# A change to a kernel

A Trainium2 kernel in Tile. Each change is traced through the code before it is run; then its result is given, and at the end why.

## The inputs

From the reference program:

~~~python
D_MODEL = 1024
BATCH = 1
SEQ = 256
DEPTH = 2
N_HEADS = 8
HEAD_DIM = 128
D_ATTN = N_HEADS * HEAD_DIM
Q_BLOCK = 128
FORGET_BIAS = 2.0
D_RNN = D_MODEL
N_RNN_BLOCKS = 16
RNN_BLOCK = D_RNN // N_RNN_BLOCKS
CONV_WIDTH = 4
LRU_C = 8.0
D_FF = 2816
NORM_EPS = 1e-6
SPLIT_POINTS = (
    D_ATTN,
    2 * D_ATTN,
    3 * D_ATTN,
    3 * D_ATTN + N_HEADS,
    3 * D_ATTN + N_HEADS + D_RNN,
    3 * D_ATTN + N_HEADS + 2 * D_RNN,
    3 * D_ATTN + N_HEADS + 2 * D_RNN + D_MODEL,
)
N_IN = 3 * D_ATTN + N_HEADS + 2 * D_RNN + 2 * D_MODEL
kernel_name = "fox_rglru_macaron_hybrid"
_drawn_inputs = setup_inputs
def setup_inputs(seed: int = 0) -> dict:
    key = jax.random.key(seed)
    ks = jax.random.split(key, 24)
    L, D, F = DEPTH, D_MODEL, D_FF
    nrm = lambda k, shape, fan_in: jax.random.normal(k, shape, jnp.float32) * (fan_in ** -0.5)
    gain = lambda k, shape: 1.0 + 0.02 * jax.random.normal(k, shape, jnp.float32)
    bias = lambda k, shape: 0.02 * jax.random.normal(k, shape, jnp.float32)
    x = jax.random.normal(ks[0], (BATCH, SEQ, D), jnp.float32)
    b_in = bias(ks[6], (L, N_IN))
    b_in = b_in.at[:, SPLIT_POINTS[2]:SPLIT_POINTS[3]].add(FORGET_BIAS)
    u = jax.random.uniform(ks[15], (L, D_RNN), jnp.float32, 0.9, 0.999)
    lru_lambda = jnp.log(u) - jnp.log1p(-u)
    return {
        "x": x,
        "ffn1_norm": gain(ks[1], (L, D)),
        "ffn1_w_gate": nrm(ks[2], (L, D, F), D),
        "ffn1_w_up": nrm(ks[3], (L, D, F), D),
        "ffn1_w_down": nrm(ks[4], (L, F, D), F),
        "mix_norm": gain(ks[5], (L, D)),
        "w_in": nrm(ks[7], (L, D, N_IN), D),
        "b_in": b_in,
        "q_norm": gain(ks[8], (L, HEAD_DIM)),
        "k_norm": gain(ks[9], (L, HEAD_DIM)),
        "conv_w": nrm(ks[10], (L, CONV_WIDTH, D_RNN), CONV_WIDTH),
        "conv_b": bias(ks[11], (L, D_RNN)),
        "lru_w_a": nrm(ks[12], (L, N_RNN_BLOCKS, RNN_BLOCK, RNN_BLOCK), RNN_BLOCK),
        "lru_b_a": bias(ks[13], (L, D_RNN)),
        "lru_w_x": nrm(ks[14], (L, N_RNN_BLOCKS, RNN_BLOCK, RNN_BLOCK), RNN_BLOCK),
        "lru_b_x": bias(ks[16], (L, D_RNN)),
        "lru_lambda": lru_lambda,
        "w_o_attn": nrm(ks[17], (L, D_ATTN, D), D_ATTN),
        "w_o_rnn": nrm(ks[18], (L, D_RNN, D), D_RNN),
        "w_out": nrm(ks[19], (L, D, D), D),
        "ffn2_norm": gain(ks[20], (L, D)),
        "ffn2_w_gate": nrm(ks[21], (L, D, F), D),
        "ffn2_w_up": nrm(ks[22], (L, D, F), D),
        "ffn2_w_down": nrm(ks[23], (L, F, D), F),
    }
def setup_inputs(seed=0):
    import zlib
    import numpy as np
    out = dict(_drawn_inputs(seed))
    spreads = {}
    factors = {'ffn1_norm': 4.309,
     'mix_norm': 4.306,
     'q_norm': 8.0,
     'k_norm': 8.0,
     'conv_b': 2.833,
     'lru_b_a': 8.0,
     'lru_b_x': 8.0,
     'ffn2_norm': 5.256}
    for name, (base, spread) in spreads.items():
        noise = np.random.default_rng([zlib.crc32(name.encode()), seed]).standard_normal(out[name].shape)
        drawn = base * np.exp(spread * noise) if base else spread * noise
        out[name] = __import__('jax').numpy.asarray(drawn.astype(out[name].dtype))
    for name, factor in factors.items():
        out[name] = (out[name] * factor).astype(out[name].dtype)
    return out
~~~

## The kernel

This version passes the check below. Parts that the changes do not touch are left out, as marked.

~~~python
import heapq
import math
import numpy as np
import concourse.bass as bass
import concourse.bacc as bacc
import concourse.tile as tile
from concourse import mybir
from concourse.bass_utils import run_bass_kernel_spmd
F32 = mybir.dt.float32
F32R = mybir.dt.float32r
AF = mybir.ActivationFunctionType
ALU = mybir.AluOpType
AX = mybir.AxisListType
L, S, D, F, H, HD = 2, 256, 1024, 2816, 8, 128
NG = F // 256
EPS = 1e-6
N_IN = 7176
OFF = {"q": 0, "k": 1024, "v": 2048, "f": 3072, "xr": 3080, "gr": 4104, "gA": 5128, "gR": 6152}
# ... lines 19 to 26 stand in the diff
    __slots__ = ("half", "fn", "done")
    def __init__(self, half, fn, done=()):
        self.half, self.fn, self.done = half, fn, list(done)
class Trunk:
    def __init__(self, ctx, tc, ws, x, xT, prm, wf, wbd, b_in, out):
        self.tc, self.nc = tc, tc.nc
        self.ws, self.x_in, self.xT_in, self.prm, self.wf, self.wbd, self.b_in, self.out = (
            ws, x, xT, prm, wf, wbd, b_in, out)
        pool = lambda name, **k: ctx.enter_context(tc.tile_pool(name=name, **k))
        self.const = pool("const", bufs=1)
        self.sb = pool("sb", bufs=1)
        self.ps = pool("ps", bufs=1, space=bass.MemoryType.PSUM)
# ... lines 39 to 94 stand in the diff
    def run(self):
        steps = self.steps
        first, last = {}, {}
# ... lines 98 to 113 stand in the diff
                    self.load_piece(loaded)
                    loaded += 1
                self.split_half(j)
            self.resume_due(s)
# ... lines 118 to 125 stand in the diff
        self.xl = self.t([128, 8, 256], "xl", 1, F32R)
    def rstd(self, ss, n, mean_of):
        r = self.t([128, 8], "rst", 12)[:, :n]
        self.nc.vector.tensor_scalar(r, ss, 1.0 / mean_of, EPS, op0=ALU.mult, op1=ALU.add)
# ... lines 130 to 142 stand in the diff
        cols = slice(t * 128, (t + 1) * 128)
# ... lines 144 to 194 stand in the diff
                                pattern=[[1, 128]], channel_multiplier=-1)
        ones = c.tile([128, 128], F32, name="ones")
        nc.gpsimd.memset(ones, 1.0)
        self.tri = c.tile([128, 128], F32R, name="tri_r")
# ... lines 199 to 206 stand in the diff
        nc.vector.tensor_scalar(sp, lam, -1.0, 0.0, op0=ALU.mult, op1=ALU.max)
# ... lines 208 to 215 stand in the diff
        tmp = lambda: self.t([128, 16], "tiny", 8)[:, :n].rearrange("p (a b) -> p a b", a=shape[1])
        a, e, d, s, z, q = (tmp() for _ in range(6))
        nc.vector.scalar_tensor_tensor(a, y, -1.0, y, op0=ALU.mult, op1=ALU.max)
        nc.scalar.activation(e, a, AF.Exp, scale=-1.0)
        nc.vector.tensor_scalar(d, e, 2.0, None, op0=ALU.add)
# ... lines 221 to 223 left out
        nc.vector.tensor_scalar(q, z, 1.0 / 15, None, op0=ALU.mult)
        for j in range(6, 0, -1):
            nc.vector.scalar_tensor_tensor(q, q, 1.0 / (2 * j + 1), z, op0=ALU.add, op1=ALU.mult)
        nc.vector.scalar_tensor_tensor(q, q, 1.0, s, op0=ALU.add, op1=ALU.mult)
        nc.vector.tensor_scalar(q, q, 2.0, None, op0=ALU.mult)
# ... lines 229 to 235 stand in the diff
            banks = {}
            def step(h, t):
                def fn(wh, wl):
                    if h == 0:
                        banks[t] = self.gu()
                    for kk in range(2):
# ... lines 242 to 270 stand in the diff
                down_steps([g - 1])
        down_steps([NG - 2, NG - 1])
    def glu(self, g, t, banks, st):
        nc = self.nc
        bank, r = banks[t], self.r[t]
# ... lines 276 to 296 stand in the diff
            if last:
                nc.sync.dma_start(out=self.out[t, :, w], in_=self.x[:, t, w])
        if last:
            return
        yield 2
        nl, nxt = (l, "mix") if name == "ffn1" else (l + 1, "ffn1")
# ... lines 303 to 316 stand in the diff
                    if h == 0:
                        banks[t] = self.gu()
                    for kk in range(2):
                        k, w = 2 * h + kk, slice(kk * 512, (kk + 1) * 512)
                        self.mm3(banks[t], *lhs(k, t), wh[:, w], wl[:, w], k == 0, k == 7)
                return Step(j + h, fn, [done(t, banks)] if h == 3 else [])
            order = [(h, t) for t in range(2) for h in range(4)] if tfirst else [(h, t) for h in range(4) for t in range(2)]
# ... lines 324 to 333 stand in the diff
        m_lhs = lambda k, t: (M["mh"][:, k, c(t)], M["ml"][:, k, c(t)])
        for n in range(2):
            group(y_lhs, lambda t, b, n=n: self.on_ya(M, n, t, b))
        for n in range(2):
# ... lines 338 to 380 stand in the diff
        mm(pt[:, 8:16], self.ones, fh[:, 0], start=True, stop=False)
        mm(pt[:, 8:16], self.ones, fl[:, 0], start=False, stop=False)
        mm(pt[:, 8:16], self.tri, fh[:, 1], start=False, stop=False)
        mm(pt[:, 8:16], self.tri, fl[:, 1], start=False, stop=True)
        nc.vector.tensor_copy(self.cpad[:, 0:16], pt[:, 0:16])
# ... lines 386 to 448 stand in the diff
        qh, ql, kh, kl = M["q", 0, n], M["q", 1, n], M["k", 0, n], M["k", 1, n]
        cb, cc = M["cb"], M["c"]
        dp = self.t([128, 384], "dp", 2)
        nc.vector.tensor_scalar(dp[:, 0:128], cb[:, 0, h], cc[:, h:h + 1], None, op0=ALU.subtract)
        nc.vector.tensor_scalar(dp[:, 128:384].rearrange("p (a b) -> p a b", a=2), cb[:, :, h], cc[:, 8 + h:9 + h], None,
                                op0=ALU.subtract)
# ... lines 455 to 461 stand in the diff
        nm = self.t([128, 2], "nm", 3)
        sm = self.t([128, 2], "sm", 3)
        blocks = (slice(0, 128), slice(128, 384))
        for i, b in enumerate(blocks):
# ... lines 466 to 621 stand in the diff
        self.transpose_x(t, n, M["p"][:, P_G["ffn2"]:P_G["ffn2"] + 8])
        if n == 1:
# ... lines 624 to 630 stand in the diff
            self.ffn(l, "ffn2")
# ... lines 632 to 634 left out
def _ffn_pieces(wg, wu, wd):
    gu = np.concatenate([wg.reshape(D, NG, 256), wu.reshape(D, NG, 256)], axis=2)
    gu = gu.reshape(2, 4, 128, NG, 512).transpose(3, 0, 2, 1, 4).reshape(NG, 2, 128, 2048)
    dn = wd.reshape(NG, 2, 128, D).transpose(0, 2, 1, 3).reshape(NG, 128, 2048)
    out = []
    for g in range(NG):
        out.append(gu[g])
        if 1 <= g < NG - 1:
            out.append(dn[g - 1:g])
    out.append(dn[NG - 2:])
    return out
def _weights(a):
    out = []
    for l in range(L):
        out += _ffn_pieces(a["ffn1_w_gate"][l], a["ffn1_w_up"][l], a["ffn1_w_down"][l])
        for nm, n in PROJ:
            out.append(_block(a["w_in"][l][:, OFF[nm]:OFF[nm] + 1024], n))
        for nm in ("w_o_attn", "w_o_rnn", "w_out"):
            out += [_block(a[nm][l], n) for n in range(2)]
        out += _ffn_pieces(a["ffn2_w_gate"][l], a["ffn2_w_up"][l], a["ffn2_w_down"][l])
# ... lines 655 to 665 stand in the diff
    for g, nm in enumerate(("lru_w_a", "lru_w_x")):
        w = a[nm].reshape(L, 2, 4, 2, 64, 64)
        for i in range(2):
            out[:, :, i, :, :, g, i, :] = w[:, :, :, i].transpose(0, 1, 3, 2, 4)
    return out.reshape(L, 2, 128, 4, 2, 128)
def kernel(**inputs):
    from contextlib import ExitStack
    a = {k: np.asarray(v) for k, v in inputs.items()}
    x = a["x"].reshape(S, D)
    arrays = {
        "ws": _weights(a),
        "x": x.reshape(2, 128, D),
        "xT": x.reshape(S, 8, 128).transpose(2, 1, 0),
        "prm": _params(a),
        "wf": a["w_in"][:, :, OFF["f"]:OFF["f"] + 8].reshape(L, 8, 128, 8).transpose(0, 2, 1, 3),
        "wbd": _block_diagonal(a),
        "b_in": a["b_in"],
# ... lines 683 to 685 left out
    args = [nc.dram_tensor(k, v.shape, mybir.dt.from_np(v.dtype), kind="ExternalInput").ap() for k, v in arrays.items()]
    out = nc.dram_tensor("out", (2, 128, D), F32, kind="ExternalOutput").ap()
# ... lines 688 to 690 left out
    return r.results[0]["out"].reshape(1, S, D)
~~~

## The check

Each version is built for the chip and then run in the instruction-level simulator with its race detector on. The run must end, and the outputs must be finite and agree with the reference within bounds. A version can fail by a data race, a semaphore race, a deadlock, NaN or inf, wrong values, a read of memory that it has not written, or a refusal by the build. The simulator fills memory that was never written with NaN and refuses most reads of bytes that still belong to an earlier tile. Tile gives a tile its slot at its first write; tiles of one tag take their slots in the order in which the code first writes them, while other ready work may be reordered; a deadlock over slots is found when the kernel is built.

## Change 1, to the kernel above

~~~diff
--- before.py
+++ after.py
@@ -19,8 +19,9 @@
 PROJ = [("xr", 0), ("xr", 1), ("q", 0), ("k", 0), ("v", 0), ("q", 1), ("k", 1), ("v", 1),
         ("gr", 0), ("gr", 1), ("gA", 0), ("gA", 1), ("gR", 0), ("gR", 1)]
 P_G = {"ffn1": 0, "mix": 8, "ffn2": 16}
-P_QN, P_KN, P_CW, P_CB, P_BA, P_BX, P_LAM, P_BXR, P_BGR, NP_ = 24, 25, 26, 58, 66, 74, 82, 90, 98, 106
+P_QN, P_KN, P_CW, P_CB, P_BA, P_BX, P_LAM, NP_ = 24, 25, 26, 58, 66, 74, 82, 90
 LEAD = 5
+WARM = 12
 def f32(ap):
     return ap.bitcast(F32)
 class Step:
@@ -39,56 +40,63 @@
         self.dram = pool("dram", bufs=1, space=bass.MemoryType.DRAM)
         ctx.enter_context(tc.manual_schedule())
         self.steps, self.heap, self.seq = [], [], 0
-        self.n_pieces = 0
+        self.n_pieces = self.n_gu = self.n_tmp = 0
         self.now = 0
-        self.hl = {}
+        self.hl, self.r, self.lo_on_pool = {}, {}, set()
     def t(self, shape, tag, bufs, dt=F32):
         return self.sb.tile(shape, dt, tag=tag, name=tag, bufs=bufs)
-    def acc(self):
-        return self.ps.tile([128, 512], F32, tag="acc", name="acc", bufs=4)
+    def slot(self, n, shape, dt=F32):
+        tl = self.t([128, 1036], f"R{n}", 1, dt)[:, :math.prod(shape)]
+        if len(shape) == 1:
+            return tl
+        names = "abcd"[:len(shape)]
+        return tl.rearrange(f"p ({' '.join(names)}) -> p {' '.join(names)}", **dict(zip(names, shape)))
+    def bank(self, b):
+        return self.ps.tile([128, 512], F32, tag=f"B{b}", name=f"B{b}", bufs=1)
     def gu(self):
-        return self.ps.tile([128, 512], F32, tag="gu", name="gu", bufs=3)
-    def tp(self):
-        return self.ps.tile([128, 512], F32, tag="T", name="T", bufs=1)
-    def rn(self, shape, dt=F32):
-        return self.t(shape, "rn", 8, dt)
-    def s2(self, shape, dt=F32):
-        return self.t(shape, "s2", 4, dt)
+        self.n_gu += 1
+        return self.bank(4 + self.n_gu % 3)
+    def tmp(self):
+        self.n_tmp += 1
+        return self.bank((7, 0, 1, 2, 3)[self.n_tmp % 5])
+    def s2(self, shape):
+        return self.t(shape, "s2", 4)
     def mm3(self, out, ah, al, bh, bl, start, stop):
         mm = self.nc.tensor.matmul
         mm(out, ah, bh, start=start, stop=False)
         mm(out, ah, bl, start=False, stop=False)
         mm(out, al, bh, start=False, stop=stop)
-    def split(self, hi, lo, src):
+    def split(self, hi, lo, src, pool=False):
         self.nc.scalar.copy(hi, src)
-        self.nc.vector.tensor_sub(lo, src, f32(hi))
+        (self.nc.gpsimd if pool else self.nc.vector).tensor_sub(lo, src, f32(hi))
+    def advance(self, gen):
+        try:
+            n = next(gen)
+        except StopIteration:
+            return
+        self.spawn(gen, self.now + n)
     def spawn(self, gen, at):
         self.seq += 1
         heapq.heappush(self.heap, (at, self.seq, gen))
+    def until(self, step):
+        return max(1, step - self.now)
     def resume_due(self, s):
         while self.heap and self.heap[0][0] <= s:
             at, _, gen = heapq.heappop(self.heap)
-            self.now = max(at, s) if s < 10 ** 9 else at
-            try:
-                n = next(gen)
-            except StopIteration:
-                continue
-            self.spawn(gen, self.now + n)
+            self.now = min(at, s) if s >= 10 ** 9 else s
+            self.advance(gen)
     def piece(self):
         self.n_pieces += 1
         return 2 * (self.n_pieces - 1)
-    def load_piece(self, p):
-        raw = self.t([128, 2048], "wr", 3)
-        self.raw[p] = raw
-        if p == 0:
-            for h in range(2):
-                self.nc.sync.dma_start(out=raw[:, h * 1024:(h + 1) * 1024], in_=self.ws[p, :, h * 1024:(h + 1) * 1024])
-        else:
-            self.nc.sync.dma_start(out=raw, in_=self.ws[p])
+    def load_piece(self, p, h=None):
+        if p not in self.raw:
+            self.raw[p] = self.t([128, 2048], "wr", 3)
+        w = slice(0, 2048) if h is None else slice(h * 1024, (h + 1) * 1024)
+        self.nc.sync.dma_start(out=self.raw[p][:, w], in_=self.ws[p, :, w])
     def split_half(self, j):
         hi = self.t([128, 1024], "wh", 4, F32R)
         lo = self.t([128, 1024], "wl", 4, F32R)
-        self.split(hi, lo, self.raw[j // 2][:, (j % 2) * 1024:(j % 2 + 1) * 1024])
+        self.split(hi, lo, self.raw[j // 2][:, (j % 2) * 1024:(j % 2 + 1) * 1024], j in self.lo_on_pool)
         self.hl[j] = (hi, lo)
         if j % 2:
             del self.raw[j // 2]
@@ -98,16 +106,14 @@
         for s, st in enumerate(steps):
             first.setdefault(st.half, s)
             last[st.half] = s
-        n_half = 2 * self.n_pieces
         at = {}
         prev = 0
-        for j in range(n_half):
+        for j in range(2 * self.n_pieces):
             e = max(first[j] - LEAD, prev, last[j - 4] + 1 if j >= 4 else 0)
             assert e <= first[j], (j, e, first[j])
             at.setdefault(e, []).append(j)
             prev = e
-        self.raw = {}
-        loaded = 0
+        loaded = 2
         for s, st in enumerate(steps):
             for j in at.get(s, ()):
                 while loaded < self.n_pieces and loaded <= j // 2 + 2:
@@ -118,8 +124,9 @@
             st.fn(*self.hl[st.half])
             if last[st.half] == s:
                 del self.hl[st.half]
+            self.now = s
             for gen in st.done:
-                self.spawn(gen, s + 1)
+                self.advance(gen)
         self.resume_due(10 ** 9)
     def new_xT(self):
         self.xh = self.t([128, 8, 256], "xh", 1, F32R)
@@ -130,13 +137,13 @@
         self.nc.gpsimd.tensor_tensor(r, r, self.mhalf[:, :n], op=ALU.pow)
         return r
     def stats(self, t):
-        junk = self.t([128, 1024], "junk", 1)
+        junk = self.slot(0, [1024])
         ss = self.t([128, 1], "ss", 4)
         self.nc.scalar.activation(junk, self.x[:, t], AF.Square, accum_out=ss)
         self.r[t] = self.rstd(ss, 1, D)
     def transpose_x(self, t, n, g):
         nc = self.nc
-        pt = self.acc()
+        pt = self.tmp()
         for j in range(4):
             nc.tensor.transpose(pt[:, j * 128:(j + 1) * 128], self.x[:, t, n * 512 + j * 128:n * 512 + (j + 1) * 128],
                                 self.ident)
@@ -144,51 +151,73 @@
         for j in range(4):
             k = n * 4 + j
             nc.scalar.activation(self.xh[:, k, cols], pt[:, j * 128:(j + 1) * 128], AF.Copy, scale=g[:, k:k + 1])
-        for j in range(4):
-            k = n * 4 + j
             nc.vector.scalar_tensor_tensor(self.xl[:, k, cols], pt[:, j * 128:(j + 1) * 128], g[:, k:k + 1],
                                            f32(self.xh[:, k, cols]), op0=ALU.mult, op1=ALU.subtract)
-    def transpose4(self, src, hi, lo, scale=None):
-        nc = self.nc
-        pt = self.tp()
+    def transpose4(self, src):
+        pt = self.tmp()
         for j in range(4):
-            nc.tensor.transpose(pt[:, j * 128:(j + 1) * 128], src[:, j * 128:(j + 1) * 128], self.ident)
-        p3 = pt.rearrange("p (a b) -> p a b", a=4)
-        if scale is None:
-            nc.scalar.copy(hi, p3)
-            nc.vector.tensor_sub(lo, p3, f32(hi))
-        else:
-            nc.scalar.activation(hi, p3, AF.Copy, scale=scale)
-            nc.vector.scalar_tensor_tensor(lo, p3, scale, f32(hi), op0=ALU.mult, op1=ALU.subtract)
+            self.nc.tensor.transpose(pt[:, j * 128:(j + 1) * 128], src[:, j * 128:(j + 1) * 128], self.ident)
+        return pt.rearrange("p (a b) -> p a b", a=4)
     def setup(self):
         nc, c = self.nc, self.const
+        self.cpad = c.tile([128, 128], F32, name="cpad")
+        nc.vector.memset(self.cpad, 0.0)
         self.prm_sb = c.tile([128, L, NP_], F32, name="prm")
-        xraw = [self.rn([128, 4, 256]) for _ in range(2)]
-        nc.scalar.dma_start(out=xraw[0], in_=self.xT_in[:, 0:4])
         nc.scalar.dma_start(out=self.prm_sb, in_=self.prm)
-        nc.scalar.dma_start(out=xraw[1], in_=self.xT_in[:, 4:8])
-        self.x = c.tile([128, 2, D], F32, name="x")
-        for t in range(2):
-            nc.gpsimd.dma_start(out=self.x[:, t], in_=self.x_in[t])
-        self.r = {}
+        self.raw = {}
+        xraw = [self.slot(i, [4, 256]) for i in range(2)]
+        nc.sync.dma_start(out=xraw[0][:, 0:2], in_=self.xT_in[:, 0:2])
+        self.load_piece(0, 0)
+        nc.sync.dma_start(out=xraw[0][:, 2:4], in_=self.xT_in[:, 2:4])
+        self.load_piece(0, 1)
+        nc.sync.dma_start(out=xraw[1], in_=self.xT_in[:, 4:8])
+        self.load_piece(1, 0)
+        self.load_piece(1, 1)
+        warm = self.bank(7)
+        for _ in range(WARM):
+            nc.tensor.matmul(warm[:, 0:128], self.cpad, self.cpad, start=True, stop=True)
         self.ident = c.tile([128, 128], F32, name="ident")
         nc.gpsimd.memset(self.ident, 1.0)
         nc.gpsimd.affine_select(out=self.ident, in_=self.ident, compare_op=ALU.is_equal, fill=0.0, base=0,
                                 pattern=[[-1, 128]], channel_multiplier=1)
+        self.one = c.tile([128, 2], F32, name="one")
+        nc.vector.memset(self.one, 1.0)
         self.mhalf = c.tile([128, 8], F32, name="mhalf")
         nc.vector.memset(self.mhalf, -0.5)
         self.new_xT()
         g = self.prm_sb[:, 0, P_G["ffn1"]:P_G["ffn1"] + 8]
-        for k in range(8):
-            xk = xraw[k // 4][:, k % 4]
-            nc.scalar.activation(self.xh[:, k], xk, AF.Copy, scale=g[:, k:k + 1])
-            nc.vector.scalar_tensor_tensor(self.xl[:, k], xk, g[:, k:k + 1], f32(self.xh[:, k]),
-                                           op0=ALU.mult, op1=ALU.subtract)
-    def setup2(self):
+        xsq = [self.slot(2 + i, [4, 256]) for i in range(2)]
+        def gains(ks):
+            for k in ks:
+                xk = xraw[k // 4][:, k % 4]
+                nc.scalar.activation(self.xh[:, k], xk, AF.Copy, scale=g[:, k:k + 1])
+                nc.vector.scalar_tensor_tensor(self.xl[:, k], xk, g[:, k:k + 1], f32(self.xh[:, k]),
+                                               op0=ALU.mult, op1=ALU.subtract)
+            a, b = xraw[ks[0] // 4], xsq[ks[0] // 4]
+            w = slice(ks[0] % 4, ks[-1] % 4 + 1)
+            nc.gpsimd.tensor_mul(b[:, w], a[:, w], a[:, w])
+        gains((0, 1))
+        def rest():
+            for ks in ((2, 3), (4, 5), (6, 7)):
+                gains(ks)
+                yield 1
+            self.x = c.tile([128, 2, D], F32, name="x")
+            for t in range(2):
+                nc.sync.dma_start(out=self.x[:, t], in_=self.x_in[t])
+            yield self.until(6)
+            pt = self.bank(7)
+            for t in range(2):
+                for k in range(8):
+                    nc.tensor.matmul(pt[:, 2 * t:2 * t + 2], xsq[k // 4][:, k % 4, t * 128:(t + 1) * 128], self.one,
+                                     start=k == 0, stop=k == 7)
+            r = self.rstd(pt[:, 0:4], 4, D)
+            for t in range(2):
+                self.r[t] = r[:, 2 * t:2 * t + 1]
+            yield self.until(14)
+            self.constants()
+        self.spawn(rest(), 0)
+    def constants(self):
         nc, c = self.nc, self.const
-        for t in range(2):
-            self.stats(t)
-        yield 8
         tri = c.tile([128, 128], F32, name="tri")
         nc.gpsimd.memset(tri, 1.0)
         nc.gpsimd.affine_select(out=tri, in_=tri, compare_op=ALU.is_ge, fill=0.0, base=0,
@@ -199,8 +228,8 @@
         self.ones = c.tile([128, 128], F32R, name="ones_r")
         nc.vector.tensor_copy(self.tri, tri)
         nc.vector.tensor_copy(self.ones, ones)
-        self.cpad = c.tile([128, 128], F32, name="cpad")
-        nc.vector.memset(self.cpad, 0.0)
+        self.hb = c.tile([128, L, 16], F32, name="hb")
+        nc.vector.tensor_scalar(self.hb, self.prm_sb[:, :, P_BA:P_BA + 16], 0.5, None, op0=ALU.mult)
         lam = self.prm_sb[:, :, P_LAM:P_LAM + 8]
         sp = c.tile([128, L, 8], F32, name="sp")
         lp = self.log1pexp(lam, [128, L, 8])
@@ -208,8 +237,8 @@
         nc.vector.tensor_add(sp, sp, lp)
         self.sp_pos = c.tile([128, L, 8], F32, name="sp_pos")
         self.sp_neg = c.tile([128, L, 8], F32, name="sp_neg")
-        nc.vector.tensor_scalar(self.sp_pos, sp, 8.0, None, op0=ALU.mult)
-        nc.vector.tensor_scalar(self.sp_neg, sp, -8.0, None, op0=ALU.mult)
+        nc.vector.tensor_scalar(self.sp_pos, sp, 4.0, None, op0=ALU.mult)
+        nc.vector.tensor_scalar(self.sp_neg, sp, -4.0, None, op0=ALU.mult)
     def log1pexp(self, y, shape):
         nc = self.nc
         n = math.prod(shape[1:])
@@ -229,7 +258,7 @@
         return q
     def ffn(self, l, name):
         st = {}
-        groups = [None] * NG
+        final = name == "ffn2" and l == L - 1
         def gu_steps(g):
             j = self.piece()
             self.piece()
@@ -242,29 +271,34 @@
                         k, c, w = 2 * h + kk, slice(t * 128, (t + 1) * 128), slice(kk * 512, (kk + 1) * 512)
                         self.mm3(banks[t], self.xh[:, k, c], self.xl[:, k, c], wh[:, w], wl[:, w], k == 0, k == 7)
                 return Step(j + h, fn, [self.glu(g, t, banks, st)] if h == 3 else [])
-            order = [(h, t) for t in range(2) for h in range(4)] if g == 0 else [(h, t) for h in range(4) for t in range(2)]
+            tfirst = (g == 0 and self.steps) or g == NG - 1
+            order = [(h, t) for t in range(2) for h in range(4)] if tfirst else [(h, t) for h in range(4) for t in range(2)]
             self.steps += [step(h, t) for h, t in order]
         def down_steps(gs):
             halves = []
             for g in gs:
                 j = self.piece()
                 halves += [(g, kk, j + kk) for kk in range(2)]
-            def step(g, kk, j, t):
+            def step(g, kk, j, t, ns=(0, 1)):
+                end = g == NG - 1 and kk == 1
                 def fn(wh, wl):
                     if g == 0 and kk == 0 and t == 0:
                         for i in range(4):
-                            st["acc", i // 2, i % 2] = self.acc()
+                            st["acc", i // 2, i % 2] = self.bank(i)
                     hT = st["hT", g]
                     c = slice(t * 128, (t + 1) * 128)
-                    for n in range(2):
+                    for n in ns:
                         w = slice(n * 512, (n + 1) * 512)
                         self.mm3(st["acc", t, n], hT[:, 0, kk, c], hT[:, 1, kk, c], wh[:, w], wl[:, w],
-                                 g == 0 and kk == 0, g == NG - 1 and kk == 1)
-                return Step(j, fn, [self.ffn_end(l, name, t, st)] if g == NG - 1 and kk == 1 else [])
-            if len(gs) > 1:
+                                 g == 0 and kk == 0, end)
+                return Step(j, fn, [self.ffn_end(l, name, t, st, ns)] if end else [])
+            if len(gs) == 1:
+                self.steps += [step(*h, t) for h in halves for t in range(2)]
+            elif final:
+                self.steps += [step(*h, 0) for h in halves]
+                self.steps += [step(*h, 1, (n,)) for n in range(2) for h in halves]
+            else:
                 self.steps += [step(*h, t) for t in range(2) for h in halves]
-            else:
-                self.steps += [step(*h, t) for h in halves for t in range(2)]
         for g in range(NG):
             gu_steps(g)
             if 1 <= g < NG - 1:
@@ -276,21 +310,21 @@
         sh = self.s2([128, 2, 256])
         nc.scalar.activation(sh[:, 0], bank[:, 0:256], AF.Silu, scale=r)
         nc.vector.scalar_tensor_tensor(sh[:, 1], bank[:, 256:512], r, sh[:, 0], op0=ALU.mult, op1=ALU.mult)
-        yield 2
+        yield 3 if t == 0 or g == NG - 1 else 4
         if t == 0:
-            st["hT", g] = self.rn([128, 2, 2, 256], F32R)
+            st["hT", g] = self.slot(5 + g % 4, [2, 2, 256], F32R)
         hT = st["hT", g]
-        pt = self.tp()
+        pt = self.bank(7)
         for kk in range(2):
             nc.tensor.transpose(pt[:, kk * 128:(kk + 1) * 128], sh[:, 1, kk * 128:(kk + 1) * 128], self.ident)
         p3 = pt[:, 0:256].rearrange("p (a b) -> p a b", a=2)
         c = slice(t * 128, (t + 1) * 128)
         nc.scalar.copy(hT[:, 0, :, c], p3)
         nc.vector.tensor_sub(hT[:, 1, :, c], p3, f32(hT[:, 0, :, c]))
-    def ffn_end(self, l, name, t, st):
+    def ffn_end(self, l, name, t, st, ns):
         nc = self.nc
         last = name == "ffn2" and l == L - 1
-        for n in range(2):
+        for n in ns:
             w = slice(n * 512, (n + 1) * 512)
             nc.vector.scalar_tensor_tensor(self.x[:, t, w], st["acc", t, n], 0.5, self.x[:, t, w],
                                            op0=ALU.mult, op1=ALU.add)
@@ -303,14 +337,17 @@
         g = self.prm_sb[:, nl, P_G[nxt]:P_G[nxt] + 8]
         if t == 0:
             self.new_xT()
+            self.n_tmp = -1
         for n in range(2):
             self.transpose_x(t, n, g)
         self.stats(t)
     def mix(self, l):
-        M = {"l": l, "p": self.prm_sb[:, l]}
+        base = len(self.steps)
+        M = {"l": l, "p": self.prm_sb[:, l], "base": base}
         def group(lhs, done, tfirst=False):
             j = self.piece()
             self.piece()
+            self.lo_on_pool.add(j + 3)
             banks = {}
             def step(h, t):
                 def fn(wh, wl):
@@ -324,10 +361,9 @@
             self.steps += [step(h, t) for h, t in order]
         c = lambda t: slice(t * 128, (t + 1) * 128)
         x_lhs = lambda k, t: (self.xh[:, k, c(t)], self.xl[:, k, c(t)])
-        base = len(self.steps)
         for i, (nm, n) in enumerate(PROJ):
-            fn = getattr(self, "on_" + nm)
-            group(x_lhs, lambda t, b, fn=fn, n=n: fn(M, n, t, b), tfirst=i == 0)
+            group(x_lhs, lambda t, b, i=i: self.projected(M, i, t, b), tfirst=i == 0)
+        self.spawn(self.prefetch(M), base - 14)
         self.spawn(self.forget(M), base + 8)
         y_lhs = lambda k, t: (M["yh"][:, k, c(t)], M["yl"][:, k, c(t)])
         r_lhs = lambda k, t: (M["yr", 0, k // 4][:, k % 4, c(t)], M["yr", 1, k // 4][:, k % 4, c(t)])
@@ -338,43 +374,62 @@
             group(r_lhs, lambda t, b, n=n: self.on_yr(M, n, t, b), tfirst=n == 1)
         for n in range(2):
             group(m_lhs, lambda t, b, n=n: self.on_out(M, n, t, b), tfirst=True)
-    def bias_row(self, M, nm, n):
-        key = ("b", nm, n)
-        if key not in M:
-            M[key] = self.t([128, 512], "bias", 3)
-            o = M["l"] * N_IN + OFF[nm] + n * 512
-            self.nc.gpsimd.dma_start(out=M[key], in_=bass.AP(tensor=self.b_in.tensor, offset=self.b_in.offset + o,
+    def bias_row(self, M, i):
+        if i >= len(PROJ):
+            return
+        nm, n = PROJ[i]
+        M["bias", i] = self.t([128, 512], "bias", 4)
+        o = M["l"] * N_IN + OFF[nm] + n * 512
+        self.nc.sync.dma_start(out=M["bias", i], in_=bass.AP(tensor=self.b_in.tensor, offset=self.b_in.offset + o,
                                                              ap=[[0, 128], [1, 512]]))
-        return M[key]
-    def affine(self, M, nm, n, t, bank, out):
-        self.nc.vector.scalar_tensor_tensor(out, bank, self.r[t], self.bias_row(M, nm, n), op0=ALU.mult, op1=ALU.add)
+    def prefetch(self, M):
+        l, dma = M["l"], self.nc.sync.dma_start
+        M["wf"] = self.t([128, 8, 8], "wf", 1)
+        dma(out=M["wf"], in_=self.wf[l])
+        M["bf"] = self.t([128, 8], "bf", 1)
+        dma(out=M["bf"], in_=bass.AP(tensor=self.b_in.tensor, offset=self.b_in.offset + l * N_IN + OFF["f"],
+                                     ap=[[0, 128], [1, 8]]))
+        yield 2
+        for i in range(4):
+            self.bias_row(M, i)
+            yield 2
+        for n in range(2):
+            M["wbd", n] = self.slot((2, 9)[n], [4, 2, 128])
+            dma(out=M["wbd", n], in_=self.wbd[l, n])
+            yield 2
+        wfh, wfl = self.t([128, 8, 8], "wfh", 1, F32R), self.t([128, 8, 8], "wfl", 1, F32R)
+        self.split(wfh, wfl, M["wf"])
+        M["wfh"], M["wfl"] = wfh, wfl
+    def projected(self, M, i, t, banks):
+        nm, n = PROJ[i]
+        if nm in ("gA", "gR"):
+            if t == 0:
+                M[nm, n] = self.t([128, 2, 512], "qk", 4) if nm == "gA" else self.slot((3, 4)[n], [2, 512])
+            out = M[nm, n][:, t]
+        else:
+            out = self.s2([128, 512])
+        self.nc.vector.scalar_tensor_tensor(out, banks[t], self.r[t], M["bias", i], op0=ALU.mult, op1=ALU.add)
+        if t == 1:
+            self.bias_row(M, i + 4)
+        return (yield from getattr(self, "on_" + nm)(M, nm, n, t, out))
     def forget(self, M):
-        nc, l = self.nc, M["l"]
-        wf = self.t([128, 8, 8], "wf", 1)
-        nc.gpsimd.dma_start(out=wf, in_=self.wf[l])
-        bf = self.t([128, 8], "bf", 1)
-        nc.gpsimd.dma_start(out=bf, in_=bass.AP(tensor=self.b_in.tensor, offset=self.b_in.offset + l * N_IN + OFF["f"],
-                                                ap=[[0, 128], [1, 8]]))
-        wfh, wfl = self.t([128, 8, 8], "wfh", 1, F32R), self.t([128, 8, 8], "wfl", 1, F32R)
-        self.split(wfh, wfl, wf)
-        for nm, n in (("q", 0), ("k", 0), ("v", 0)):
-            self.bias_row(M, nm, n)
-        yield 3
-        pt = self.tp()
+        nc = self.nc
+        pt = self.tmp()
         for t in range(2):
             for k in range(8):
                 self.mm3(pt[:, t * 8:(t + 1) * 8], self.xh[:, k, t * 128:(t + 1) * 128], self.xl[:, k, t * 128:(t + 1) * 128],
-                         wfh[:, k], wfl[:, k], k == 0, k == 7)
+                         M["wfh"][:, k], M["wfl"][:, k], k == 0, k == 7)
         f = self.t([128, 2, 8], "f", 1)
         for t in range(2):
-            nc.vector.scalar_tensor_tensor(f[:, t], pt[:, t * 8:(t + 1) * 8], self.r[t], bf, op0=ALU.mult, op1=ALU.add)
+            nc.vector.scalar_tensor_tensor(f[:, t], pt[:, t * 8:(t + 1) * 8], self.r[t], M["bf"], op0=ALU.mult, op1=ALU.add)
+        yield 1
         lp = self.log1pexp(f, [128, 2, 8])
         nc.vector.tensor_scalar(f, f, 0.0, None, op0=ALU.min)
         nc.vector.tensor_sub(f, f, lp)
         fh, fl = self.t([128, 2, 8], "fh", 1, F32R), self.t([128, 2, 8], "fl", 1, F32R)
         self.split(fh, fl, f)
         yield 4
-        pt = self.tp()
+        pt = self.tmp()
         mm = nc.tensor.matmul
         mm(pt[:, 0:8], self.tri, fh[:, 0], start=True, stop=False)
         mm(pt[:, 0:8], self.tri, fl[:, 0], start=False, stop=True)
@@ -386,63 +441,60 @@
         M["c"] = self.t([128, 16], "c", 2)
         nc.vector.tensor_copy(M["c"], self.cpad[:, 0:16])
         yield 2
-        pt = self.tp()
+        pt = self.tmp()
         nc.tensor.transpose(pt[:, 0:128], self.cpad, self.ident)
         cT = self.t([16, 128], "cT", 1)
         nc.vector.tensor_copy(cT, pt[0:16, 0:128])
+        yield 1
         cd = self.dram.tile([16, 128], F32, tag="cd", name="cd", bufs=2)
         nc.gpsimd.dma_start(out=cd, in_=cT)
         cb = self.t([128, 2, 8, 128], "cb", 1)
         nc.gpsimd.dma_start(out=cb.rearrange("p t h s -> p (t h s)"),
                             in_=bass.AP(tensor=cd.tensor, offset=cd.offset, ap=[[0, 128], [1, 2048]]))
         M["cb"] = cb
-    def on_q(self, M, n, t, banks):
-        return self.qk(M, "q", n, t, banks)
-    def on_k(self, M, n, t, banks):
-        return self.qk(M, "k", n, t, banks)
-    def qk(self, M, nm, n, t, banks):
-        nc = self.nc
-        raw = self.s2([128, 512])
-        self.affine(M, nm, n, t, banks[t], raw)
+    def on_q(self, M, nm, n, t, raw):
+        return self.qk(M, nm, n, t, raw)
+    def on_k(self, M, nm, n, t, raw):
+        return self.qk(M, nm, n, t, raw)
+    def qk(self, M, nm, n, t, raw):
+        nc = self.nc
+        yield 1
         ss = self.t([128, 4], "ss4", 4)
         for h in range(4):
             junk = self.t([128, 128], "junk1", 2)
             nc.scalar.activation(junk, raw[:, h * 128:(h + 1) * 128], AF.Square, accum_out=ss[:, h:h + 1])
+        yield 2
         rs = self.rstd(ss, 4, HD)
-        M["rs", nm, n, t] = rs
+        yield 2
         if nm == "k":
             for h in range(4):
                 w = slice(h * 128, (h + 1) * 128)
                 nc.vector.tensor_scalar(raw[:, w], raw[:, w], rs[:, h:h + 1], None, op0=ALU.mult)
+            yield 2
         else:
             rq = self.t([128, 4], "rq", 8)
             nc.vector.tensor_scalar(rq, rs, HD ** -0.5, None, op0=ALU.mult)
             M["rq", n, t] = rq
-        yield 3 if nm == "k" else 2
+            if n == 1:
+                yield self.until(M["base"] + 53 + t)
         if t == 0:
             for i in range(2):
                 M[nm, i, n] = self.t([128, 4, 256], "qk", 4, F32R)
-        col = P_QN if nm == "q" else P_KN
+        g = M["p"][:, (P_QN if nm == "q" else P_KN):][:, 0:1]
         c = slice(t * 128, (t + 1) * 128)
-        self.transpose4(raw, M[nm, 0, n][:, :, c], M[nm, 1, n][:, :, c], scale=M["p"][:, col:col + 1])
+        hi, lo = M[nm, 0, n][:, :, c], M[nm, 1, n][:, :, c]
+        pt = self.transpose4(raw)
+        nc.scalar.activation(hi, pt, AF.Copy, scale=g)
+        nc.vector.scalar_tensor_tensor(lo, pt, g, f32(hi), op0=ALU.mult, op1=ALU.subtract)
         if nm == "k" and t == 1:
             for h in range(4):
-                self.spawn(self.head(M, 4 * n + h), self.now + 2 + 4 * h)
-            if n == 0:
-                for a in (("q", 1), ("k", 1)):
-                    self.bias_row(M, *a)
-        return
-    def on_v(self, M, n, t, banks):
-        nc = self.nc
-        raw = self.s2([128, 512])
-        self.affine(M, "v", n, t, banks[t], raw)
+                self.spawn(self.head(M, 4 * n + h), self.now + 1 + 4 * h)
+    def on_v(self, M, nm, n, t, raw):
         if t == 0:
             for i in range(2):
-                M["v", i, n] = self.t([128, 2, 512], "v", 4, F32R)
+                M["v", i, n] = self.slot(i, [2, 512], F32R) if n else self.t([128, 2, 512], "v", 2, F32R)
         self.split(M["v", 0, n][:, t], M["v", 1, n][:, t], raw)
-        if t == 1 and n == 0:
-            self.bias_row(M, "v", 1)
-        yield 0
+        yield 1
     def head(self, M, h):
         nc = self.nc
         n, hh = divmod(h, 4)
@@ -455,7 +507,8 @@
         diag = dp.rearrange("p (a b) -> p a b", a=3)[:, 0:3:2]
         nc.gpsimd.affine_select(out=diag, in_=diag, compare_op=ALU.is_ge, fill=1e38, base=0,
                                 pattern=[[0, 2], [-1, 128]], channel_multiplier=1)
-        pt = self.acc()
+        yield 2
+        pt = self.tmp()
         self.mm3(pt[:, 0:128], qh[:, hh, 0:128], ql[:, hh, 0:128], kh[:, hh, 0:128], kl[:, hh, 0:128], True, True)
         self.mm3(pt[:, 128:384], qh[:, hh, 128:256], ql[:, hh, 128:256], kh[:, hh], kl[:, hh], True, True)
         lg = self.t([128, 384], "lg", 2)
@@ -466,156 +519,146 @@
             nc.vector.scalar_tensor_tensor(lg[:, b], pt[:, b], M["rq", n, i][:, hh:hh + 1], dp[:, b],
                                            op0=ALU.mult, op1=ALU.subtract)
             nc.vector.tensor_reduce(nm[:, i:i + 1], lg[:, b], axis=AX.X, op=ALU.max, negate=True)
+        yield 1
         for i, b in enumerate(blocks):
             nc.scalar.activation(lg[:, b], lg[:, b], AF.Exp, bias=nm[:, i:i + 1], accum_out=sm[:, i:i + 1])
+        yield 1
         nc.vector.reciprocal(sm, sm)
         for i, b in enumerate(blocks):
             nc.vector.tensor_scalar(lg[:, b], lg[:, b], sm[:, i:i + 1], None, op0=ALU.mult)
-        yield 4
-        pt = self.acc()
+        yield 2
+        pt = self.tmp()
         for j in range(3):
             nc.tensor.transpose(pt[:, j * 128:(j + 1) * 128], lg[:, j * 128:(j + 1) * 128], self.ident)
         ph, pl = self.t([128, 384], "ph", 2, F32R), self.t([128, 384], "pl", 2, F32R)
         nc.scalar.copy(ph, pt[:, 0:384])
         nc.vector.tensor_sub(pl, pt[:, 0:384], f32(ph))
-        yield 3
+        yield 2
         vh, vl = M["v", 0, n], M["v", 1, n]
         w = slice(hh * 128, (hh + 1) * 128)
-        if h % 2 == 0:
-            M["ypt"] = self.acc()
-        o = M["ypt"][:, (h % 2) * 256:(h % 2 + 1) * 256]
+        o = self.tmp()
         mm = nc.tensor.matmul
         a = ((vh, ph), (vh, pl), (vl, ph))
         for i, (vv, pp) in enumerate(a):
-            mm(o, vv[:, 0, w], pp[:, 0:256], start=i == 0, stop=False)
+            mm(o[:, 0:256], vv[:, 0, w], pp[:, 0:256], start=i == 0, stop=False)
         for i, (vv, pp) in enumerate(a):
             mm(o[:, 128:256], vv[:, 1, w], pp[:, 256:384], start=False, stop=i == 2)
         if h == 0:
             M["yh"], M["yl"] = self.t([128, 8, 256], "yh", 1, F32R), self.t([128, 8, 256], "yl", 1, F32R)
-        if h % 2 == 1:
-            p3 = M["ypt"].rearrange("p (a b) -> p a b", a=2)
-            nc.scalar.copy(M["yh"][:, h - 1:h + 1], p3)
-            nc.vector.tensor_sub(M["yl"][:, h - 1:h + 1], p3, f32(M["yh"][:, h - 1:h + 1]))
-    def to_channels(self, n, t, bank, pair):
-        nc = self.nc
-        raw = self.s2([128, 512])
-        nc.scalar.activation(raw, bank, AF.Copy, scale=self.r[t])
-        yield 2
+        nc.scalar.copy(M["yh"][:, h], o[:, 0:256])
+        nc.vector.tensor_sub(M["yl"][:, h], o[:, 0:256], f32(M["yh"][:, h]))
+    def on_xr(self, M, nm, n, t, raw):
+        nc = self.nc
+        yield 3
         if t == 0:
-            pair += [self.acc(), self.acc()]
-        for j in range(4):
-            o = (j % 2) * 256 + t * 128
-            nc.tensor.transpose(pair[j // 2][:, o:o + 128], raw[:, j * 128:(j + 1) * 128], self.ident)
-    def on_xr(self, M, n, t, banks):
-        nc = self.nc
-        pair = M.setdefault(("xr", n), [])
-        yield from self.to_channels(n, t, banks[t], pair)
+            xp = M["xp", n] = self.slot((0, 7)[n], [4, 259])
+            nc.gpsimd.memset(xp[:, :, 0:3], 0.0)
+        xp = M["xp", n]
+        nc.scalar.copy(xp[:, :, 3 + t * 128:131 + t * 128], self.transpose4(raw))
         if t == 0:
             return
+        yield 2
         p, l = M["p"], M["l"]
-        xp = self.rn([128, 4, 259])
-        nc.gpsimd.memset(xp[:, :, 0:3], 0.0)
-        for j in range(4):
-            ct = 4 * n + j
-            nc.scalar.activation(xp[:, j, 3:259], pair[j // 2][:, (j % 2) * 256:(j % 2 + 1) * 256], AF.Identity,
-                                 bias=p[:, P_BXR + ct:P_BXR + ct + 1])
-        wr = self.rn([128, 4, 2, 128])
-        nc.gpsimd.dma_start(out=wr, in_=self.wbd[l, n])
-        yield 1
-        xc = self.rn([128, 4, 256])
+        xc = M["xc", n] = self.slot((1, 8)[n], [4, 256])
         cw = lambda ct, k: p[:, P_CW + 4 * ct + k:P_CW + 4 * ct + k + 1]
         for j in range(4):
             ct = 4 * n + j
             nc.scalar.activation(xc[:, j], xp[:, j, 0:256], AF.Identity, scale=cw(ct, 0), bias=p[:, P_CB + ct:P_CB + ct + 1])
+        yield 1
         for j in range(4):
             for k in range(1, 4):
                 nc.vector.scalar_tensor_tensor(xc[:, j], xp[:, j, k:k + 256], cw(4 * n + j, k), xc[:, j],
                                                op0=ALU.mult, op1=ALU.add)
-        yield 2
-        wh, wl = self.rn([128, 4, 2, 128], F32R), self.rn([128, 4, 2, 128], F32R)
-        self.split(wh, wl, wr)
-        yield 1
-        xh, xl = self.rn([128, 4, 256], F32R), self.rn([128, 4, 256], F32R)
-        self.split(xh, xl, xc)
-        yield 3
-        rt, it = self.rn([128, 4, 256]), self.rn([128, 4, 256])
+            yield 1
+        wh, wl = self.slot(3, [4, 2, 128], F32R), self.slot(4, [4, 2, 128], F32R)
+        self.split(wh, wl, M["wbd", n], pool=True)
+        yield 1
+        if n == 0:
+            xh, xl = self.slot(5, [4, 256], F32R), self.slot(6, [4, 256], F32R)
+        else:
+            xh, xl = (self.t([128, 8, 256], y, 1, F32R)[:, 0:4] for y in ("yh", "yl"))
+        self.split(xh, xl, xc, pool=True)
+        yield 4
+        rt, it = self.slot((0, 7)[n], [4, 256]), self.slot((2, 9)[n], [4, 256])
+        hb = lambda g, ct: self.hb[:, l, g * 8 + ct:g * 8 + ct + 1]
         for j in range(4):
             ct = 4 * n + j
-            pt = self.acc()
-            for g, (dst, b) in enumerate(((rt, P_BA), (it, P_BX))):
+            pt = self.tmp()
+            for g in range(2):
                 self.mm3(pt[:, g * 256:(g + 1) * 256], wh[:, j, g], wl[:, j, g], xh[:, j], xl[:, j], True, True)
-            for g, (dst, b) in enumerate(((rt, P_BA), (it, P_BX))):
-                nc.scalar.activation(dst[:, j], pt[:, g * 256:(g + 1) * 256], AF.Sigmoid, bias=p[:, b + ct:b + ct + 1])
-            if j % 2:
-                yield 1
-        nc.vector.tensor_mul(xc, it, xc)
-        a = self.rn([128, 4, 256])
+            for g, dst in enumerate((rt, it)):
+                nc.scalar.activation(dst[:, j], pt[:, g * 256:(g + 1) * 256], AF.Tanh, scale=0.5, bias=hb(g, ct))
+            yield 1
+        nc.vector.scalar_tensor_tensor(xc, it, 1.0, xc, op0=ALU.add, op1=ALU.mult)
+        a = M["a", n] = self.slot((5, 6)[n], [4, 256])
+        M["rt", n], M["it", n] = rt, it
+        sp = lambda s, ct: s[:, l, ct:ct + 1]
         for j in range(4):
             ct = 4 * n + j
-            nc.scalar.activation(a[:, j], rt[:, j], AF.Exp, scale=self.sp_neg[:, l, ct:ct + 1])
-            nc.scalar.activation(rt[:, j], rt[:, j], AF.Tanh, scale=self.sp_pos[:, l, ct:ct + 1])
+            nc.scalar.activation(a[:, j], rt[:, j], AF.Exp, scale=sp(self.sp_neg, ct), bias=sp(self.sp_neg, ct))
+        yield 1
+        for j in range(4):
+            ct = 4 * n + j
+            nc.scalar.activation(rt[:, j], rt[:, j], AF.Tanh, scale=sp(self.sp_pos, ct), bias=sp(self.sp_pos, ct))
         yield 2
         nc.scalar.activation(it, a, AF.Square)
+        yield 1
         nc.vector.scalar_tensor_tensor(rt, it, 1.0, rt, op0=ALU.add, op1=ALU.mult)
-        nc.scalar.activation(rt, rt, AF.Sqrt)
-        yield 1
-        nc.vector.tensor_mul(xc, rt, xc)
-        hs = self.rn([128, 4, 256])
-        for j in range(4):
-            nc.vector.tensor_tensor_scan(hs[:, j], a[:, j], xc[:, j], 0.0, op0=ALU.mult, op1=ALU.add)
-        M["hs", n] = hs
-    def on_gr(self, M, n, t, banks):
-        nc = self.nc
-        pair = M.setdefault(("gr", n), [])
-        yield from self.to_channels(n, t, banks[t], pair)
+        if n == 0:
+            return
+        yield 2
+        for i in range(2):
+            nc.scalar.activation(M["rt", i], M["rt", i], AF.Sqrt, scale=0.25)
+        for i in range(2):
+            yield 1
+            nc.vector.tensor_mul(M["xc", i], M["rt", i], M["xc", i])
+            hs = M["hs", i] = self.slot((2, 9)[i], [4, 256])
+            for j in range(4):
+                if j == 2:
+                    yield 1
+                nc.vector.tensor_tensor_scan(hs[:, j], M["a", i][:, j], M["xc", i][:, j], 0.0, op0=ALU.mult, op1=ALU.add)
+    def on_gr(self, M, nm, n, t, raw):
+        nc = self.nc
+        yield 3
+        if t == 0:
+            M["ge", n] = self.slot((3, 4)[n], [4, 256])
+        ge = M["ge", n]
+        nc.scalar.copy(ge[:, :, t * 128:(t + 1) * 128], self.transpose4(raw))
         if t == 0:
             return
-        ge = self.rn([128, 4, 256])
-        for j in range(4):
-            ct = 4 * n + j
-            nc.scalar.activation(ge[:, j], pair[j // 2][:, (j % 2) * 256:(j % 2 + 1) * 256], AF.Gelu_apprx_tanh,
-                                 bias=M["p"][:, P_BGR + ct:P_BGR + ct + 1])
-        yield 1
-        hs = M["hs", n]
-        nc.vector.tensor_mul(ge, ge, hs)
-        yield 1
-        for i in range(2):
-            M["yr", i, n] = self.t([128, 4, 256], "qk", 4, F32R)
-        self.split(M["yr", 0, n], M["yr", 1, n], ge)
-        if n == 0:
-            for a in (("gA", 0), ("gA", 1), ("gR", 0)):
-                self.bias_row(M, *a)
-    def on_gA(self, M, n, t, banks):
-        return self.gate(M, "gA", n, t, banks)
-    def on_gR(self, M, n, t, banks):
-        return self.gate(M, "gR", n, t, banks)
-    def gate(self, M, nm, n, t, banks):
-        if t == 0:
-            M["s" + nm, n] = self.rn([128, 2, 512])
-        g = M["s" + nm, n][:, t]
-        self.affine(M, nm, n, t, banks[t], g)
-        self.nc.scalar.activation(g, g, AF.Sigmoid)
-        if nm == "gA" and n == 0 and t == 1:
-            self.bias_row(M, "gR", 1)
-        yield 0
+        yield self.until(M["base"] + 86)
+        nc.scalar.activation(ge, ge, AF.Gelu_apprx_tanh)
+        yield 2
+        hi, lo = (self.slot(s, [4, 256], F32R) for s in ((5, 6), (7, 8))[n])
+        nc.gpsimd.tensor_mul(ge, ge, M["hs", n])
+        yield 3
+        M["yr", 0, n], M["yr", 1, n] = hi, lo
+        self.split(hi, lo, ge)
+    def gate(self, M, nm, n, t, g):
+        yield 1
+        self.nc.scalar.activation(g, g, AF.Tanh, scale=0.5)
+    on_gA = on_gR = gate
     def on_ya(self, M, n, t, banks):
-        g = M["sgA", n][:, t]
-        self.nc.vector.tensor_mul(g, banks[t], g)
-        yield 0
+        g = M["gA", n][:, t]
+        self.nc.vector.scalar_tensor_tensor(g, g, 1.0, banks[t], op0=ALU.add, op1=ALU.mult)
+        yield 1
     def on_yr(self, M, n, t, banks):
         nc = self.nc
-        m, g = M["sgA", n][:, t], M["sgR", n][:, t]
-        nc.vector.tensor_mul(g, banks[t], g)
+        m, g = M["gA", n][:, t], M["gR", n][:, t]
+        nc.vector.scalar_tensor_tensor(g, g, 1.0, banks[t], op0=ALU.add, op1=ALU.mult)
         nc.vector.tensor_add(m, m, g)
-        yield 2
+        yield 3 if t == 0 else 2
         if n == 0 and t == 0:
             M["mh"], M["ml"] = self.t([128, 8, 256], "yh", 1, F32R), self.t([128, 8, 256], "yl", 1, F32R)
         k, c = slice(4 * n, 4 * n + 4), slice(t * 128, (t + 1) * 128)
-        self.transpose4(m, M["mh"][:, k, c], M["ml"][:, k, c])
+        hi, lo = M["mh"][:, k, c], M["ml"][:, k, c]
+        pt = self.transpose4(m)
+        nc.scalar.copy(hi, pt)
+        nc.vector.tensor_sub(lo, pt, f32(hi))
     def on_out(self, M, n, t, banks):
         nc = self.nc
         w = slice(n * 512, (n + 1) * 512)
-        nc.vector.tensor_add(self.x[:, t, w], banks[t], self.x[:, t, w])
+        nc.vector.scalar_tensor_tensor(self.x[:, t, w], banks[t], 0.5, self.x[:, t, w], op0=ALU.mult, op1=ALU.add)
         yield 2
         if n == 0 and t == 0:
             self.new_xT()
@@ -624,7 +667,6 @@
             self.stats(t)
     def build(self):
         self.setup()
-        self.spawn(self.setup2(), 2)
         for l in range(L):
             self.ffn(l, "ffn1")
             self.mix(l)
@@ -655,11 +697,9 @@
     return np.concatenate(out, axis=0)
 def _params(a):
     col = lambda v: v.reshape(L, 8, 128).transpose(0, 2, 1)
-    b = a["b_in"]
     parts = [col(a["ffn1_norm"]), col(a["mix_norm"]), col(a["ffn2_norm"]), a["q_norm"][:, :, None], a["k_norm"][:, :, None],
              a["conv_w"].reshape(L, 4, 8, 128).transpose(0, 3, 2, 1).reshape(L, 128, 32), col(a["conv_b"]),
-             col(a["lru_b_a"]), col(a["lru_b_x"]), col(a["lru_lambda"]),
-             col(b[:, OFF["xr"]:OFF["xr"] + D]), col(b[:, OFF["gr"]:OFF["gr"] + D])]
+             col(a["lru_b_a"]), col(a["lru_b_x"]), col(a["lru_lambda"])]
     return np.concatenate(parts, axis=2).transpose(1, 0, 2)
 def _block_diagonal(a):
     out = np.zeros((L, 2, 2, 64, 4, 2, 2, 64), np.float32)
~~~

### Trace

1. The diff, hunk by hunk.
   - Constants: `NP_` goes from 106 to 90, `WARM` is added.
   - Allocators: `slot(n)` gives tags R0–R9, one buffer each of 1036 words. `bank(b)` gives PSUM tags B0–B7. `gu` rotates over B4–B6 and `tmp` over B7,0,1,2,3.
   - Scheduler: `done` generators advance at once, and `until` is added. `load_piece` can load halves, and `lo_on_pool` moves some `lo` splits to GpSimd.
   - Setup: warm matmuls, squares into R2/R3, rstd through a matmul; `constants` runs at step 14.
   - ffn: `tfirst`, the `final` order, hT in R5–R8.
   - mix: `prefetch`, `projected`, and xr/gr/gate algebra with Tanh. q, k, v and heads are re-timed.
   - `_params` drops two parts.

2. Space. PSUM has eight one-bank tags, B0–B7, against 4+3+1 before. In SBUF ten slots of 4144 B replace eight `rn` and `junk`; `v` loses two 4 KiB buffers and `bias` gains one 2 KiB buffer. The net is a decrease.

3. Start-up. `rest()` is spawned at 0: gains (2,3) at step 0, (4,5) at 1, (6,7) at 2, `x` at 3, rstd at 6. The first ffn has `self.steps` empty, so g=0 runs h-major: h=1 (k=2,3) is step 2 and h=2 is step 4, both after their gains. `glu` for t=0 reads `self.r[t]` at the end of step 6. `resume_due(6)` runs before that step's `fn`, so `self.r` exists. The two PSUM groups in `pt` (columns 0:2, 2:4) run one after the other, and per the Trainium skill's PSUM page `first_mm` clears bits, not data, so the finished columns stay.

4. Weight ring. Pieces 0 and 1 are loaded in setup and `loaded = 2`. Splitting half j first loads up to `j // 2 + 2`; three `wr` buffers suffice because piece p-1 was fully split before. For gu of g=10 in t-first order, half h is last used at 4+h, and the following down halves first run at 8+h, so `e <= first[j]` holds; the `final` order only prolongs the last four halves.

5. ffn PSUM. `glu` uses B7 and reads it in the same slice. The accumulators B0–B3 live from the first down step to `ffn_end`. Could a `tmp` take one of them meanwhile? `self.n_tmp = -1` at t=0 makes the calls 7, 0, then 1, 2 for t=1. At t=0, B0 and B1 have been read by the two residual updates before the yield; B2 is read at base-1 and taken at base+1. No bank is wanted while its older tile still has later uses.

6. hT. g=10 with t-first: t=0 glu ends at local step 3, transposed at 6, needed at 10. t=1 ends at 7, transposed at 10, needed at 14. Slot 5+g%4 comes back four groups later, after the down step of g.

7. xr0, steps counted from base: t=1 arrives at 7, copies at 10, xc (R1) at 12, conv 13–16, wh/wl (R3/R4) at 17, xh/xl (R5/R6) at 18, gate matmuls 22–25, a (R5) at 26, final product at 30. rt takes R0, whose xp was last read at 16; it takes R2, whose wbd was read at 17. The stats junk in R0 was last written at base+1, before xp0 at 6.

8. xr1: t=1 at 15, copy 18, xc (R8) 20, conv 21–24, wh/wl at 25. Is R3 still wanted by xr0's j=3 matmul, also at 25? The heap orders equal times by `seq`. xr0 was pushed for 22 at step 18 and xr1 at step 21, and both then yield 1, so xr0 keeps going first. The matmul precedes the new write in program order, so no slot cycle arises. xh1/xl1 borrow `yh`/`yl` from 26 to 33; head 0 takes those tags at 47.

9. The rest of the slots. hs0 in R2 at 41 (it0 read at 30); hs1 in R9 at 43 (it1 read at 38). v1 in R0/R1 at 62 (rt0 read at 41, xc0 at 41–42). ge in R3/R4 from 73. yr in R5–R8: split at 91, with a0, a1, rt1, xc1 all dead by 44. gR in R3/R4 at 102 and 110, ge last read at 91. Each is free in program order.

10. The `qk` tag has four buffers. Heads 0–3 start at 39, 43, 47, 51 and do logits two steps later, the last at 53. q1 t=0 waits `until(base + 53)`. At 51, head 3 (pushed at 38) resumes before q1 (pushed at 49), so at 53 the logits of head 3 come first and q0 is finished before q1's first write. k1 writes at 61. Heads 4–7 read q1/k1 until 77; gA0 first writes at 86. That tie was the tightest point.

11. Other rings. `s2`: at most two to four live; q1 t=1 is released at 54 before k1's write in that step. `bias` i+4 is issued after t=1 has read bias i. `rst`: 2 + 8 + 2 tiles fit 12. Every `tmp` bank is consumed before the next yield. `prefetch` splits wf at base+0, ahead of `forget` at base+8.

12. Operands. `split(..., pool=True)` is used on weights, wbd and xc, all SBUF, so GpSimd touches no PSUM. `transpose4` results are read by scalar and vector only.

13. Algebra. sigmoid(z) = (1+tanh(z/2))/2 and `hb` is half of columns 66:82, i.e. BA then BX. Exp with scale and bias -4·sp gives exp(-8·sp·r); Tanh with 4·sp gives tanh(8·sp·r), and (1+a²)·tanh = 1-a². `xc` carries a factor 2, undone by `Sqrt` scale 0.25. Gates carry 2, undone by 0.5 in `on_out`. xr and gr biases now come through `bias_row`. Parameter columns sum to 24+2+32+32 = 90 = `NP_`.

14. Weighing. No fault is left standing. The riskiest access is R3/R4 at step 25 together with the `qk` reuse at 53, both closed by `self.seq` in `heapq.heappush(self.heap, (at, self.seq, gen))`. The forecast is that the version passes; the remaining doubt is a slot order miscounted or a builder rule not in print.

Verdict before the run: it passes the check (chance of passing: 84 in 100).

### Result

The version passed the check.

## Why change 1 passed

A near version deadlocked:

~~~text
DeadlockException: Deadlock detected!
Tile R3_3299 (needed by I-3300, InstTensorScalarPtr from kernel.py::411) is waiting for a slot of tag 'R3' (without tag= or offset=, a tile's tag is its name) of pool 'sb' (bufs=1); all of that tag's slots are held by R3_3053.
Tile wr_3346 (needed by I-3347, InstDMACopy from kernel.py::95) is waiting for a slot of tag 'wr' (without tag= or offset=, a tile's tag is its name) of pool 'sb' (bufs=3); all of that tag's slots are held by wr_3181, wr_3254, wr_3301.
[cut]
~~~

From that version to this one:

~~~diff
--- before.py
+++ after.py
@@ -405,5 +405,5 @@
         if nm in ("gA", "gR"):
             if t == 0:
-                M[nm, n] = self.slot({"gA": (3, 4), "gR": (2, 9)}[nm][n], [2, 512])
+                M[nm, n] = self.t([128, 2, 512], "qk", 4) if nm == "gA" else self.slot((3, 4)[n], [2, 512])
             out = M[nm, n][:, t]
         else:
~~~

The place that the near version broke is R3. `on_gr` fills `ge` in `self.slot((3, 4)[n], [4, 256])` from base+73 and stalls at `yield self.until(M["base"] + 86)`. It multiplies at 88 and reads `ge` last at 91, in `self.split(hi, lo, ge)`. The gA0 projection, group 10, ends its t=0 at 10·8+6 = 86.

The near version put gA in (3, 4), so its first write came at 86, five steps before that last read. That write is a vector instruction, and the split's `tensor_sub` follows it on vector, in the written order that `tc.manual_schedule()` keeps. The write waits for the slot; the slot waits for a read queued behind the write. The message says R3_3299, needed at line 411, the projection's write, waits for R3_3053; it does not name the latter, but R3 has one buffer and `ge` is the R3 tile first written just before gA0. The full `wr` ring is likely a consequence.

Here `self.t([128, 2, 512], "qk", 4) if nm == "gA"` takes a tag whose q1/k1 tiles are last read by head 7's logits at 77. gR gets R3/R4 only at 102 and 110. The deciding rule, from the stated slot behaviour and the message: under a manual schedule, a single-buffer tag's next tile needs, ahead of its first write, every access to the old one, read or write, that would otherwise be queued behind that write or depend on it.

On a chip. No chip run of this version is shown, and a pass in the simulator leaves that open.

The trace in hindsight. The forecast was right. Steps 9 and 10 decided it: `ge` last read at 91 against gR at 102 and 110, and q1/k1 read until 77 against gA0 at 86. Recounted, these hold, as do xr0's 22–25, xr1's 30–33, the step-53 tie and the 90 parameter columns. Step 14 ranked step 25 and step 53 as riskiest; the near run shows the R3 hand-over from `ge` to a gate was the one that had failed, and step 9 had closed it. The pass settles the doubt about a miscounted slot order and about builder rules.

To carry over. When tiles of different stages are moved onto one single-buffer tag under a manual schedule, compare the new tile's first-write step with the old tile's last access, read or write, counting every delayed `yield` of the generator that holds it.
